# A change to a kernel

A Trainium2 kernel in raw Bass. Each change is traced through the code before it is run; then its result is given, and at the end why.

## The inputs

From the reference program:

~~~python
D_MODEL = 1024
BATCH = 1
SEQ = 128
DEPTH = 4
DEC_BATCH = 1
DEC_SEQ = 256
PAST_LEN = 128
GRID_W = 64
N_MIXERS = 3
N_GMLP_LAYERS = (DEPTH + 2) // 3
N_SSD_LAYERS = (DEPTH + 1) // 3
N_HGRN_LAYERS = DEPTH // 3
ALPHA = (2.0 * DEPTH) ** 0.25
BETA = (8.0 * DEPTH) ** -0.25
LN_EPS = 1e-5
GMLP_CHUNK = 128
GMLP_WIDTH = 2 * D_MODEL
GMLP_GROUPS = 8
GMLP_GROUP_DIM = GMLP_WIDTH // GMLP_GROUPS
SSD_INNER = 2 * D_MODEL
SSD_HEADDIM = 64
SSD_HEADS = SSD_INNER // SSD_HEADDIM
SSD_GROUPS = 4
SSD_STATE = 128
SSD_CONV = 3
SSD_CHUNK = 128
SSD_CONV_DIM = SSD_INNER + 2 * SSD_GROUPS * SSD_STATE
SSD_IN_DIM = SSD_INNER + SSD_CONV_DIM + 2 * SSD_HEADS
HGRN_HEADS = 8
HGRN_KDIM = 128
HGRN_VDIM = D_MODEL // HGRN_HEADS
HGRN_KW = HGRN_HEADS * HGRN_KDIM
HGRN_VW = HGRN_HEADS * HGRN_VDIM
HGRN_CHUNK = 64
HGRN_IN_DIM = 3 * HGRN_KW + 2 * HGRN_VW
N_EXPERTS = 16
N_EXPERT_GROUPS = 4
EXPERTS_PER_GROUP = N_EXPERTS // N_EXPERT_GROUPS
TOP_K = 2
D_EXPERT = 256
~~~

The reference program's inputs, by name, type and shape:

~~~text
x_prompt: float32 [1, 128, 1024]
x_sample: float32 [1, 256, 1024]
state_ssd: float32 [1, 1, 2, 32, 64, 128]
state_hgrn: float32 [1, 1, 2, 8, 128, 128]
c: float32 [1, 1024]
c_ctx: float32 [1024]
w_mod: float32 [4, 1024, 6144]
b_mod: float32 [4, 6144]
ln_g: float32 [4, 2, 1024]
ln_b: float32 [4, 2, 1024]
gmlp_w_in: float32 [2, 1024, 4096]
gmlp_ln_g: float32 [2, 2048]
gmlp_ln_b: float32 [2, 2048]
gmlp_w_s: float32 [2, 8, 128, 128]
gmlp_b_s: float32 [2, 8, 128]
gmlp_w_out: float32 [2, 2048, 1024]
ssd_w_in: float32 [1, 1024, 5184]
ssd_conv_w: float32 [1, 3, 3072]
ssd_conv_b: float32 [1, 3072]
ssd_dt_bias: float32 [1, 2, 32]
ssd_a_log: float32 [1, 2, 32]
ssd_d_skip: float32 [1, 32]
ssd_norm_g: float32 [1, 2048]
ssd_w_out: float32 [1, 2048, 1024]
hgrn_w_in: float32 [1, 1024, 5120]
hgrn_lb_logits: float32 [4, 2, 1024]
hgrn_norm_g: float32 [1, 128]
hgrn_w_out: float32 [1, 1024, 1024]
moe_w_router: float32 [1024, 16]
moe_b_router: float32 [16]
moe_w_gu: float32 [4, 16, 1024, 512]
moe_w_down: float32 [4, 16, 256, 1024]
~~~

## The kernel

This version passes the check below. Parts that the changes do not touch are left out, as marked.

~~~python
import math
from contextlib import ExitStack
import concourse.bass as bass
import numpy as np
from concourse import mybir
F32 = mybir.dt.float32
F32R = mybir.dt.float32r
U32 = mybir.dt.uint32
I32 = mybir.dt.int32
BF16 = mybir.dt.bfloat16
ALU = mybir.AluOpType
ACT = mybir.ActivationFunctionType
AX = mybir.AxisListType
P = 128
# ... lines 15 to 17 left out
T = LC + LS
NT = T // P
# ... lines 20 to 29 left out
HH = 8
LEVELS = 7
# ... lines 32 to 96 left out
    slots, fills, before, held, count, narrow, i = [], [], [], {}, [0] * RING, 0, 0
# ... lines 98 to 121 left out
def trunk(nc, A, O):
# ... lines 123 to 135 left out
    with ctx:
# ... lines 137 to 161 left out
        ident = fixed("ident", [P, P])
# ... lines 163 to 256 left out
        hq = ar("hq", [P, HH, T], F32, 0)
        span = HH * T
        hk_flat = ar("hk", [P, 2 * span + P], F32, 12)
        hf_flat = ar("hf", [P, 2 * span + P], F32, 36)
        hk, hf = [a[:, 0:2 * span].rearrange("p (d h t) -> p d h t", d=2, h=HH) for a in (hk_flat, hf_flat)]
        hoh = ar("hoh", [P, HH, T], F32R, 12)
        hol = ar("hol", [P, HH, T], F32R, 24)
        hv = ar("hv", [P, NT, D], F32, 60)
        lvl = ar("lvl", [P, LEVELS, P], U32, 72)
        uws = [ar("uw0", [P, 2, T], F32, 76), ar("uw1", [P, 2, T], F32, 79), ar("uw2", [P, 2, T], F32, 85.75)]
        att = yr("att", [P, T], F32, 10)
        hs0 = yr("hs0", [P, 2, HH, P], F32, 0)
# ... lines 269 to 277 left out
        hrt = ar("hrt", [P, NT, HH], F32, 83)
        hrr = ar("hrr", [P, NT, HH], F32, 83.25)
        ps = ctx.enter_context(nc.psum_tensor("ps", [P, 8, 512], F32))
        def bank(b):
            return ps[:, b, 0:T]
        raw_in = [sem(f"raw_in{i}") for i in range(RING)]
        hst_out = [sem(f"hst_out{d}") for d in range(2)]
        names = """cols_in x_in consts_set hi_ready lo_ready sub_done w_sub wq_ready mac_step pe_mod_used mod_row mod_summed mod_read cond_ready
# ... lines 286 to 294 left out
            hgrn_in q_evac f_act k_ready f_ln scan_ready vi_evac u_sub u_exp uw_ready lv_done lv_read
            kh_exp kh_ready khT_done khT_read hst_done hs1_ready qe_exp qe_ready o_done o_read
            hms_done hstd rr_ready bc_done g_evac hg_act gated hon_ready hoh_ready hol_ready hmask_set conv_pad st_out edec_ready lb_act lb_vec""".split()
        S = {n: sem(n) for n in names}
# ... lines 299 to 302 left out
        def _(sp):
            def load(c, src):
# ... lines 305 to 316 left out
                fill(c, src)
            def fill(c, src):
                dst = ring[:, slot_of[c], :].rearrange("p (k n) -> p k n", k=src.shape[1])
                sp.dma_start(dst, src).then_inc(raw_in[slot_of[c]], 16)
# ... lines 321 to 335 left out
            for j in range(START_MODS):
                load_mod(0, j // 2 + MOD_GROUP * (j % 2))
                if j == 3:
                    sp.dma_start(x[:, :, :], A["x_t"]).then_inc(S["x_in"], 16)
                    sp.dma_start(h32[:, :, 0:LS], A["pos_t"]).then_inc(S["x_in"], 16)
                    sp.dma_start(ident[:, :], A["masks"][:, 0:P]).then_inc(S["x_in"], 16)
                    sp.dma_start(le0[:, :], A["masks"][:, P:2 * P]).then_inc(S["const_in"], 16)
                    sp.dma_start(wrt[:, :, :], A["w_router"].rearrange("(k p) e -> p k e", p=P)).then_inc(S["router_in"], 16)
            for l in range(DEPTH):
# ... lines 345 to 380 left out
                else:
# ... lines 382 to 384 left out
                    sp.dma_start(lvl[:, :, :], A["levels"]).then_inc(S["hgrn_in"], 16)
# ... lines 386 to 397 left out
                for what, j in moe_order(l):
# ... lines 399 to 401 left out
                    w, e = divmod(j, EG)
# ... lines 403 to 406 left out
                    one = slice(w * EG + e, w * EG + e + 1) if w < NG else bass.ds(first[w] + e, 1)
# ... lines 408 to 412 left out
            for d in range(2):
                sp.wait_ge(hst_out[d], 16 * HH)
# ... lines 415 to 425 left out
        def toks(t):
            return slice(t * P, (t + 1) * P)
        def act_ssd(act, l, feed):
            for j in range(24):
# ... lines 430 to 443 left out
                if j == 3:
                    act.wait_ge(S["acs_done"], 3)
                    act.activation(acst[:, :, :].rearrange("p t n -> p (t n)"), bank(6), ACT.Copy).then_inc(S["dt_act"], 1)
# ... lines 447 to 457 left out
            for n in range(15):
                act.wait_ge(S["xpose_done"], n + 1)
                t, g = divmod(n, 5)
                dst = xt[:, t, g * 512:(g + 1) * 512] if g < 4 else bt[:, t, :]
                act.activation(dst, ps[:, 4 + n % 4, :], ACT.Copy).then_inc(S["xpose_read"], 1)
            for g in range(SG_):
                act.wait_ge(S["cb_done"], g + 1)
                act.activation(cb[:, :, :].rearrange("p t n -> p (t n)"), bank(6 + g % 2), ACT.Copy).then_inc(S["cb_read"], 1)
# ... lines 466 to 494 left out
            for j in range(17):
                if j % 2 == 0 and j < 8:
                    feed(sb((l, "z"), SCAN_Z + j // 2) + 3)
                if j % 2 == 0 and 2 <= j < 10:
# ... lines 499 to 502 left out
                    act.activation(szt[:, f % 2, :], bank(f % 4), ACT.Silu).then_inc(S["z_act"], 1)
# ... lines 504 to 512 left out
            act.activation(srr[:, :], bank(6), ACT.Sqrt, bias=eps[:, 0:1], scale=0.5).then_inc(S["rms_std"], 1)
            for m in range(8):
                feed(sb((l, "out"), 2 * m + 2) + 3)
        def pool_ssd(pool, l, feed):
            pool.memset(stg[:, :, :], 0.0).then_inc(S["conv_pad"], 1)
            feed(sb((l, "z")) + 3)
            for u in range(24):
                if (u % 6) // 2:
# ... lines 521 to 524 left out
                    pool.tensor_tensor(e, e,
                                       bc[:, 4 + g, toks(t)].unsqueeze(1).to_broadcast([P, 8, P]), ALU.mult).then_inc(S["ce_ready"], 1)
                if u % 6 and z_of(u - 1) is not None:
                    feed(sb((l, "z"), z_of(u - 1)) + 3)
            for j in range(16):
                feed(sb((l, "z"), min(SCAN_Z + j // 2, 15)) + 3)
                pool.wait_ge(S["syh_ready"], j + 1)
                pool.tensor_tensor(syl[:, j, :], sgy[:, j % 2, :], syh[:, j, :].bitcast(F32), ALU.subtract).then_inc(S["syl_ready"], 1)
        def pe_ssd(pe, l, claim, release, full, by_token, out_tiles, product, row_blocks, full_block):
# ... lines 534 to 536 left out
            def dt_block(k):
                w = slice(k * P + 64, (k + 1) * P)
                for t in range(NT):
                    o = ps[:, 4, t * 64:(t + 1) * 64]
                    pe.matmul(o, hh[:, k, toks(t)], whi[:, (nth[s] + 1) % SPL, w], start=(k + t == 0), stop=False)
                    pe.matmul(o, hl[:, k, toks(t)], whi[:, (nth[s] + 1) % SPL, w], start=False, stop=False)
                    ins = pe.matmul(o, hh[:, k, toks(t)], wlo[:, (nth[s] + 1) % SPL, w], start=False, stop=(k == KD - 1 and t == NT - 1))
                return ins
            first = [(0, dt_block, 2)]
            for j in range(2):
                pe.wait_ge(S["lo_ready"], nth[sb((l, "xs"), j)] + 1)
                claim(j, "stage_ready", j + 1)
                first.append((j, full_block(sb((l, "xs"), j), bank(j)), 1))
            row_blocks(l, *first)
            for j in range(24):
                s = sb((l, "xs"), j)
                pe.wait_ge(S["lo_ready"], nth[s] + 1)
                if j >= 2:
                    claim(j % 4, "stage_ready", j + 1)
                    full(s, bank(j % 4), hh, hl)
# ... lines 557 to 568 left out
                if j == 2:
                    pe.wait_ge(S["dt_vec"], 4)
                    claim(6, "dt_vec", 5)
                    for t in range(NT):
                        for o in (0, 64):
                            ins = pe.matmul(ps[o:o + 64, 6, toks(t)], acs[:, t, :], ident[:, :], start=True, stop=True)
                    ins.then_inc(S["acs_done"], 1)
            pe.wait_ge(S["dt_act"], 5)
            for n in range(15):
                t, g = divmod(n, 5)
                pe.wait_ge(S["xbc_ready"], 4 * g + 4)
                claim(4 + n % 4, "xpose_read", n + 1)
                for i in range(4):
                    src = xs[:, 4 * g + i, toks(t)] if g < 4 else bc[:, i, toks(t)]
                    ins = pe.transpose(ps[:, 4 + n % 4, i * P:(i + 1) * P], src, ident[:, :])
                ins.then_inc(S["xpose_done"], 1)
            pe.wait_ge(S["xbc_ready"], 24)
            def sums(u, first):
                t, h0 = (u % 6) // 2, (u // 6) * 8 + (u % 2) * 4
                for d in range(2):
                    for r in range(4):
                        h = d * 32 + h0 + r
                        ins = pe.matmul(ps[:, 2 * (u % 2) + d, r * P:(r + 1) * P], pick[:, h:h + 1].to_broadcast([P, P]),
# ... lines 592 to 600 left out
            def differ(u):
# ... lines 602 to 604 left out
                for d in range(2):
                    b = ps[:, 2 * (u % 2) + d, :].rearrange("p (r n) -> p r n", r=4)
                    c = d * 32 + h0
                    pe.matmul(b, acst[:, t, :], drop[:, c:c + 4].unsqueeze(2).to_broadcast([P, 4, P]), start=True, stop=False)
                    pe.matmul(b, ident_r[:, :], lim_r[:, d, :].unsqueeze(1).to_broadcast([P, 4, P]), start=False, stop=False)
                sums(u, False).then_inc(S["diff_done"], 1)
            def z_half(f, part):
# ... lines 612 to 615 left out
                for k in range(4 * part, 4 * part + 4):
                    w = slice(k * P, (k + 1) * P)
                    ins = product(bank(4 + f % 2), whi[:, nth[s] % SPL, w], wlo[:, nth[s] % SPL, w], hh[:, k, :], hl[:, k, :],
# ... lines 619 to 621 left out
            for g in range(SG_):
# ... lines 623 to 625 left out
                for t in range(NT):
                    ins = pe.matmul(ps[:, 6 + g % 2, toks(t)], bc[:, g, toks(t)], bc[:, 4 + g, toks(t)], start=True, stop=True)
# ... lines 628 to 642 left out
                for u in range(6 * g, 6 * g + 6):
# ... lines 644 to 659 left out
                    for r in range(4):
                        o = ps[64 * (r % 2):64 * (r % 2) + 64, 6 + u % 2, (r // 2) * P:(r // 2 + 1) * P]
                        hc = slice((4 * q + r) * SP_, (4 * q + r + 1) * SP_)
# ... lines 663 to 671 left out
            def squares(j):
                pe.wait_ge(S["gsq_ready"], j + 1)
                pe.matmul(bank(6), mean_d[:, :], ssq[:, j % 2, :], start=(j == 0),
                          stop=(j == 15)).then_inc(S["rms_done"], 1)
            claim(6, "rms_std", 1)
            for j in range(16):
                if j % 2 == 0 and j < 8:
# ... lines 679 to 682 left out
                    full(s, bank(f % 4), hh, hl)
# ... lines 684 to 688 left out
        def dve_ssd(dve, l, link, start_residual, residual, out_chunk_mods, mod_take):
            w3 = lambda n: dtw[:, n, :].rearrange("p (t h) -> p t h", t=NT)
            dve.wait_ge(S["sub_done"], nth[sb((l, "dt"))] + 2)
            link(dve.tensor_tensor(w3(0), ps[:, 4, 0:NT * 64].rearrange("p (t h) -> p t h", t=NT),
                                   c_("dtb", 0, 64).unsqueeze(1).to_broadcast([P, NT, 64]), ALU.add))
# ... lines 694 to 699 left out
            link(dve.tensor_tensor(dtw[:, 5, :], dtw[:, 2, :], dtw[:, 5, :], ALU.subtract))
# ... lines 701 to 705 left out
            dve.scalar_tensor_tensor(out=dta[:, :, :], in0=dt[:, :, :], scalar=-1.0,
                                     in1=ea[:, :].unsqueeze(1).to_broadcast([P, NT, 64]), op0=ALU.mult,
# ... lines 708 to 710 left out
            dve.tensor_tensor(dend[:, :, :].rearrange("p t h -> p (t h)"), ps[:, 5, 0:NT * 64],
                              acs[:, :, :].rearrange("p t h -> p (t h)"), ALU.subtract).then_inc(S["dt_vec"], 1)
# ... lines 713 to 716 left out
            link(dve.tensor_copy(ident_r[:, :], ident[:, :]))
            link(dve.tensor_tensor(pick[:, :], ident[:, 0:64], ident[:, 64:P], ALU.add))
            link(dve.tensor_scalar(drop[:, :], pick[:, :].bitcast(F32), -1.0, None, ALU.mult))
            for j in range(24):
                if j == 3:
                    dve.wait_ge(S["dt_act"], 6)
                    dve.tensor_tensor(acst[64:P, :, :].rearrange("p t n -> p (t n)"), bank(6)[64:P, :],
                                      acst[64:P, :, :].rearrange("p t n -> p (t n)").bitcast(F32), ALU.subtract).then_inc(S["dt_vec"], 1)
# ... lines 725 to 732 left out
            heads = lambda a, t, d, g: a[:, t, d * 32 + 8 * g:d * 32 + 8 * g + 8].unsqueeze(2).to_broadcast([P, 8, SP_])
            by_head = lambda a: a.rearrange("p (h w) -> p h w", w=SP_)
            def y_out(u):
                t, g, q = (u % 6) // 2, u // 6, u % 2
                dve.wait_ge(S["ydone"], u + 1)
                for i in range(2):
                    f = 4 * g + 2 * q + i
                    ins = dve.scalar_tensor_tensor(out=xs[:, f, toks(t)], in0=xs[:, f, toks(t)], scalar=c_("dskip", f),
# ... lines 741 to 796 left out
            for m in range(KD):
                out_chunk_mods(l, m, 1)
                dve.wait_ge(S["sub_done"], nth[sb((l, "out"), 2 * m + 1)] + 1)
                link(dve.tensor_tensor(sout[:, m % 2, :], bank(m % 4), srr[:, :], ALU.mult))
# ... lines 801 to 803 left out
        def act_hgrn(act, l, feed):
# ... lines 805 to 807 left out
            for j in range(8):
# ... lines 809 to 811 left out
                act.activation(hq[:, j, :], bank(j % 4), ACT.Copy).then_inc(S["q_evac"], 1)
            for j in range(16):
# ... lines 814 to 816 left out
                act.activation(hk[:, j // 8, j % 8, :], bank(j % 4), ACT.Sigmoid).then_inc(S["f_act"], 1)
# ... lines 818 to 828 left out
            def head_over(h):
                act.wait_ge(S["o_done"], h + 1)
                act.activation(hq[:, h, :], bank(2), ACT.Copy)
                act.activation(hk[:, 1, h, :], bank(2), ACT.Square).then_inc(S["o_read"], 1)
            def key_decay(h, i):
# ... lines 834 to 838 left out
                act.activation(hkh[:, n % 2, :], hf[:, d, h, toks(t)], ACT.Exp, scale=-1.0,
# ... lines 840 to 852 left out
                act.wait_ge(S["stout_read"], 2 * SG_ + 2 * h + j + 1)
                act.dma_start(O["n_hgrn"][:, j, h, :], hsto[j][:, :]).then_inc(hst_out[j], 16)
            for i in range(4):
                key_decay(0, i)
            state_out(0, 0)
            state_out(0, 1)
            for h in range(HH):
                more = h + 1 < HH
                for j in range(LEVELS):
# ... lines 862 to 868 stand in the diff
                            act.wait_ge(S["sub_done"], nth[sb((l, "g"), h - 1)] + 1)
                            act.activation(hf[:, 0, h - 1, :], bank(GATE_BANK), ACT.Copy).then_inc(S["g_evac"], 1)
                        state_decay(h)
                    if j < 4 and more:
                        key_decay(h + 1, j)
                    if j == 2:
                        if h:
                            head_over(h - 1)
                        act.activation(hqe[:, :, :], hf[:, :, h, LC:T], ACT.Exp).then_inc(S["qe_exp"], 1)
# ... lines 878 to 881 left out
            for j in range(HH - 1):
                act.activation(hf[:, 0, j, :], hf[:, 0, j, :], ACT.Silu).then_inc(S["hg_act"], 1)
            head_over(HH - 1)
            act.wait_ge(S["hms_done"], 1)
            act.activation(hrt[:, :, :], ps[:, 2, SUM_COL:SUM_COL + NT * HH].rearrange("p (t h) -> p t h", h=HH), ACT.Sqrt, bias=eps[:, 0:1],
                           scale=1.0 / P).then_inc(S["hstd"], 1)
            act.wait_ge(S["sub_done"], nth[sb((l, "g"), HH - 1)] + 1)
            act.activation(hf[:, 0, HH - 1, :], bank(GATE_BANK), ACT.Silu).then_inc(S["hg_act"], 1)
            for d in range(2):
                act.wait_ge(hst_out[d], 16 * HH)
            for j in range(HH):
# ... lines 893 to 899 left out
        def halves(a, j):
            return a.rearrange("p (b two n) -> p b two n", two=2, n=1 << j)
        def two_rows(a, start, stride):
            return a[:, start:start + 2 * stride].rearrange("p (two y) -> p two y", two=2)
        def blocks(a, x, j):
            return a[:, :, x:x + T].rearrange("p two (b x) -> p b two x", x=2 << j)[:, :, :, 0:1 << j]
        def paired(a, h, j):
            return blocks(two_rows(a, 0, span + (1 << j)), h * T, j)
        def crossed(h, j):
            hw = 1 << j
            start = max(0, (h + 1) * T + 2 * hw - span)
            return blocks(two_rows(hf_flat, start, span - hw)[:, ::-1, :], h * T + hw - start, j)
        def border(h, j, rev=False):
            a = two_rows(hf_flat, 0, span + 1)
            a = a[:, ::-1, :] if rev else a
            a = a[:, :, h * T + (1 << j) - 1:(h + 1) * T:2 << j].rearrange("p two b -> p b two")
# ... lines 916 to 923 stand in the diff
            pool.memset(hmask[:, :].rearrange("p (t n) -> p t n", t=NT)[:, :, 0:1], 0.0).then_inc(S["hmask_set"], 1)
            feed(sb((l, "g")) + 3)
# ... lines 926 to 936 stand in the diff
                h, j = divmod(n, LEVELS)
# ... lines 938 to 944 stand in the diff
                    pool.tensor_tensor(hqe[:, :, :], hqe[:, :, :], hq[:, h, LC:T].unsqueeze(1).to_broadcast([P, 2, LS]),
                                       ALU.mult).then_inc(S["qe_ready"], 1)
                if h and j == LEVELS - 1:
                    feed(sb((l, "g"), h) + 3)
            for j in range(8):
                pool.wait_ge(S["hoh_ready"], j + 1)
                pool.tensor_tensor(hol[:, j, :], hon[:, j % 2, :], hoh[:, j, :].bitcast(F32), ALU.subtract).then_inc(S["hol_ready"], 1)
        def pe_hgrn(pe, l, claim, release, full, by_token, out_tiles, mod_sum, product, row_blocks, full_block):
            first = []
            for part, n, name in (("q", 8, "q_evac"), ("f", 16, "f_act")):
                for j in range(n):
# ... lines 956 to 958 left out
                    if part == "q" and j < 4:
                        first.append((max(0, j - 1), full_block(s, bank(j)), 1))
                        if j == 3:
                            row_blocks(l, *first)
                    else:
                        full(s, bank(j % 4), hh, hl)
# ... lines 965 to 979 left out
            def gate_step(h, k):
# ... lines 981 to 985 left out
                w = slice(k * P, (k + 1) * P)
                ins = product(bank(GATE_BANK), whi[:, nth[s] % SPL, w], wlo[:, nth[s] % SPL, w], hh[:, k, :], hl[:, k, :], k == 0, k == KD - 1)
                if k == KD - 1:
                    ins.then_inc(S["sub_done"], 1)
            def square_sums(h):
                pe.wait_ge(S["o_read"], h + 1)
                for t in range(NT):
                    c = SUM_COL + t * HH + h
                    ins = pe.matmul(ps[:, 2, c:c + 1], hk[:, 1, h, toks(t)], ones[:, 0:1], start=True, stop=True)
                if h == HH - 1:
                    ins.then_inc(S["hms_done"], 1)
            def turn(h, i):
# ... lines 998 to 1001 left out
                pe.transpose(ps[:, 4 + n % 2, 0:P], hkh[:, n % 2, :], ident[:, :]).then_inc(S["khT_done"], 1)
            def state(h, i):
                n, (t, d) = 4 * h + i, STATES[i]
                pe.wait_ge(S["khT_read"], n + 1)
                if i >= 2:
                    pe.wait_ge(S["stout_read"], 2 * SG_ + 2 * h + i - 1)
                elif h:
                    pe.wait_ge(S["hs1_ready"], 2 * h - 1 + i)
# ... lines 1010 to 1016 stand in the diff
                    pe.wait_ge(S["o_read"], h)
                hc = slice(h * P, (h + 1) * P)
                for t in range(NT):
                    o = ps[:, 2, toks(t)]
                    ins = pe.matmul(o, hv[:, t, hc], att[:, toks(t)], start=True, stop=(t == 0))
                    if t:
                        pe.matmul(o, hs0[:, 0, h, :] if t == 1 else hs1[:, 0, :], hqe[:, 0, toks(t - 1)], start=False, stop=False)
                        ins = pe.matmul(o, hs1[:, 1, :] if t == 1 else hs0[:, 1, h, :], hqe[:, 1, toks(t - 1)], start=False, stop=True)
                ins.then_inc(S["o_done"], 1)
            for i in range(4):
                turn(0, i)
                if i:
                    state(0, i - 1)
# ... lines 1030 to 1043 stand in the diff
                    output(h - 1)
                gate_step(h, j)
                if j == 4 and h:
                    square_sums(h - 1)
                if h + 1 < HH:
                    if 2 <= j <= 5:
                        turn(h + 1, j - 2)
                    if 4 <= j <= 5:
                        state(h + 1, j - 4)
                    if j == 7:
# ... lines 1054 to 1060 stand in the diff
            for h in range(HH):
                claim(h % 4, "hon_ready", h + 1)
                for t in range(NT):
                    ins = pe.matmul(ps[:, h % 4, toks(t)], hrr[:, t, h:h + 1].to_broadcast([P, P]), ident[:, :], start=True, stop=True)
                ins.then_inc(S["bc_done"], 1)
            out_tiles(l, hoh, hol, 1, "hol_ready", 0)
        def dve_hgrn(dve, l, link, start_residual, residual, out_chunk_mods, mod_take, mod_chunk):
            lg = lambda i: c_("lbl", 16 * i, 16)
            e = lambda i: lbt2[:, 16 * i:16 * i + 16]
# ... lines 1070 to 1072 left out
            link(dve.tensor_tensor(lbt2[:, 0:64].rearrange("p (i c) -> p i c", i=DEPTH), c_("lbl", 0, 64).rearrange("p (i c) -> p i c", i=DEPTH),
                                   e(4).unsqueeze(1).to_broadcast([P, DEPTH, 16]), ALU.subtract))
# ... lines 1075 to 1082 left out
            link(dve.tensor_tensor(e(4), e(4), e(0), ALU.subtract))
            link(dve.tensor_scalar(e(5), e(4), -1.0, 1.0, ALU.mult, ALU.add))
            for j in range(16):
# ... lines 1086 to 1090 left out
                f, k = hf[:, j // 8, j % 8, :], hk[:, j // 8, j % 8, :]
# ... lines 1092 to 1102 left out
            def key(h, i):
                n, (t, d) = 4 * h + i, STATES[i]
                dve.wait_ge(S["kh_exp"], n + 1)
                dve.tensor_tensor(hkh[:, n % 2, :], hkh[:, n % 2, :], hk[:, d, h, toks(t)], ALU.mult).then_inc(S["kh_ready"], 1)
            def key_turned(h, i):
                n = 4 * h + i
                dve.wait_ge(S["khT_done"], n + 1)
                if n >= 2:
                    dve.wait_ge(S["hst_done"], n - 1)
                dve.tensor_copy(hkt[:, n % 2, :], ps[:, 4 + n % 2, 0:P]).then_inc(S["khT_read"], 1)
            def carry(h, i):
                t, d = STATES[i]
                dve.wait_ge(S["edec_ready"], 2 * h + i - 1)
                dve.wait_ge(S["hst_done"], 4 * h + i + 1)
# ... lines 1117 to 1163 stand in the diff
                    if 3 <= j <= 6:
                        key_turned(h + 1, j - 3)
                    if 1 <= j <= 4:
                        key(h + 1, j - 1)
                pick(g)
            for j in range(HH):
                if j == HH - 1:
                    dve.wait_ge(S["hstd"], 1)
                    dve.reciprocal(hrr[:, :, :], hrt[:, :, :]).then_inc(S["rr_ready"], 1)
                dve.wait_ge(S["hg_act"], j + 1)
                dve.wait_ge(S["o_read"], j + 1)
                dve.tensor_tensor(hq[:, j, :], hq[:, j, :], hf[:, 0, j, :], ALU.mult).then_inc(S["gated"], 1)
            for j in range(HH):
# ... lines 1177 to 1180 left out
                dve.scalar_tensor_tensor(out=hon[:, j % 2, :], in0=hq[:, j, :], scalar=c_("hng", 0), in1=bank(j % 4), op0=ALU.mult,
# ... lines 1182 to 1184 left out
            for m in range(KD):
                out_chunk_mods(l, m, 2)
                dve.wait_ge(S["sub_done"], nth[sb((l, "out"), m)] + 1)
                residual(l, m, bank(m % 4), 16)
# ... lines 1189 to 1211 left out
        def _(act):
# ... lines 1213 to 1222 left out
            def layer_norm(q, last=False):
# ... lines 1224 to 1227 left out
                act.activation(std[:, :], bank(5), ACT.Sqrt, bias=eps[:, 0:1]).then_inc(S["std_ready"], 1)
# ... lines 1229 to 1238 left out
            def gmlp(l):
# ... lines 1240 to 1253 left out
                for j in range(16):
# ... lines 1255 to 1259 left out
                    act.activation(gu[:, j % 4, :], bank(j % 4), ACT.Gelu).then_inc(S["u_evac"], 1)
# ... lines 1261 to 1328 left out
        def _(pool):
            fed = [0]
            def low(n):
                s0 = order_of[n]
                pool.wait_ge(S["hi_ready"], n + 1)
                pool.tensor_tensor(split_sub(wlo, s0), raw_sub(s0), split_sub(whi, s0).bitcast(F32),
                                   ALU.subtract).then_inc(S["lo_ready"], 1)
# ... lines 1336 to 1340 left out
            def hidden_low(n):
                for k in range(KD):
                    pool.wait_ge(S["hh_ready"], 8 * n + k + 1)
                    pool.tensor_tensor(hl[:, k, :], h32[:, k, :], hh[:, k, :].bitcast(F32),
                                       ALU.subtract).then_inc(S["hl_ready"], 1)
            def gmlp(l):
                u = l // 3
                for j in range(16):
                    feed(min(sb((l, "u"), j) + 6, sb((l, "u"), 15) + 3))
                    pool.wait_ge(S["sh_ready"], 16 * u + j + 1)
                    pool.tensor_tensor(gsl[:, j, :], gs32[:, j % 2, :], gsh[:, j, :].bitcast(F32),
                                       ALU.subtract).then_inc(S["sl_ready"], 1)
# ... lines 1353 to 1368 left out
            pool.tensor_tensor(below[:, :], le0[:, :], ident[:, :], ALU.subtract).then_inc(S["below_set"], 1)
# ... lines 1370 to 1382 left out
        def _(pe):
# ... lines 1384 to 1392 left out
            def full(s0, out, rhi, rlo, k0=0, first=True, last=True, arrives=None):
                for k in range(KD):
                    w = slice(k * P, (k + 1) * P)
# ... lines 1396 to 1400 left out
            def by_token(s0, outs, arrives=None):
                pair = lambda w, k: w[:, nth[s0] % SPL:nth[s0] % SPL + 2, k * P:(k + 1) * P]
                outs = [o.rearrange("p (a n) -> p a n", a=2) for o in outs]
                for k in range(KD):
                    if arrives is not None:
                        pe.wait_ge(S["hl_ready"], 8 * arrives + k + 1)
                    for t in range(NT):
                        tk = slice(t * P, (t + 1) * P)
# ... lines 1409 to 1421 left out
            def full_block(s0, out):
                def block(k):
                    w = slice(k * P, (k + 1) * P)
                    return product(out, whi[:, nth[s0] % SPL, w], wlo[:, nth[s0] % SPL, w], hh[:, k, :], hl[:, k, :], k == 0, k == KD - 1)
                return block
            def token_block(s0, outs):
                pair = lambda w, k: w[:, nth[s0] % SPL:nth[s0] % SPL + 2, k * P:(k + 1) * P]
                outs = [o.rearrange("p (a n) -> p a n", a=2) for o in outs]
                def block(k):
                    for t in range(NT):
                        pe.matmul(outs[t], hh[:, k, toks(t)], pair(whi, k), start=(k == 0), stop=False)
                        pe.matmul(outs[t], hl[:, k, toks(t)], pair(whi, k), start=False, stop=False)
                        ins = pe.matmul(outs[t], hh[:, k, toks(t)], pair(wlo, k), start=False, stop=(k == KD - 1))
                    return ins
                return block
            def mod_sum(group, columns=range(2 * KD)):
# ... lines 1438 to 1440 left out
                for c in columns:
                    j, v = divmod(c, 2)
# ... lines 1443 to 1455 left out
            def mod_turn(group):
                pe.wait_ge(S["mod_row"], PE_GROUPS.index(group) + 1)
                claim(7, "mod_read", group + 1)
                for j in range(KD):
                    ins = pe.transpose(ps[:, 7, 2 * j:2 * j + 2], mrow[0:2, j * P:(j + 1) * P], ident[0:2, 0:2])
                ins.then_inc(S["mod_summed"], 1)
            def mean_step(q, k):
# ... lines 1463 to 1465 left out
                ins = pe.matmul(bank(6), mean_d[:, :], y[:, k, :], start=(k == 0), stop=(k == KD - 1))
                if k == KD - 1:
                    ins.then_inc(S["mean_done"], 1)
            def variance(q, group=None):
                claim(5, "std_ready", q + 1)
                for k in range(3):
# ... lines 1472 to 1477 left out
                    ins = pe.matmul(bank(5), mean_d[:, :], sq[:, k, :], start=(k == 0), stop=(k == 2))
                ins.then_inc(S["var_done"], 1)
            def out_tiles(l, rhi, rlo, halves, ready, count):
                q = 2 * l
                for m in range(KD):
                    claim(m % 4, "y_ready", 8 * q + m + 1)
                    for h in range(halves):
                        s = sb((l, "out"), halves * m + h)
                        pe.wait_ge(S["lo_ready"], nth[s] + 1)
                        full(s, bank(m % 4), rhi, rlo, 8 * h, h == 0, h == halves - 1, None if m else (ready, count + 8 * h))
# ... lines 1488 to 1492 left out
            def gmlp(l):
# ... lines 1494 to 1514 left out
                for j in range(16):
# ... lines 1516 to 1518 left out
                    full(s, bank(j % 4), hh, hl)
# ... lines 1520 to 1534 left out
            def experts(l):
# ... lines 1536 to 1538 left out
                def to_tokens(half):
                    for t in range(NT):
                        i = NT * half + t
                        claim(i % 4, "tlo_ready", 2 * NT * l + i + 1)
                        for k in range(4):
                            ins = pe.transpose(ps[:, i % 4, k * P:(k + 1) * P], h32[:, 4 * half + k, toks(t)], ident[:, :])
# ... lines 1545 to 1548 left out
                for k in range(KD):
                    pe.wait_ge(S["h32_ready"], 8 * q + k + 1)
                    for t in range(NT):
                        ins = pe.matmul(ps[:, 4 + t, 0:NE], h32[:, k, toks(t)], wrt[:, k, :], start=(k == 0), stop=(k == KD - 1))
# ... lines 1553 to 1586 left out
                pe.matmul(bank(6), ones[:, :], dslot[:, :, :].rearrange("p t n -> p (t n)"), start=True, stop=True).then_inc(S["srow_done"], 1)
# ... lines 1588 to 1590 left out
                def hidden_over(s):
# ... lines 1592 to 1596 left out
                    for i in range(2):
                        ins = pe.transpose(ps[:, 2, (s % 2) * DE + i * P:(s % 2) * DE + (i + 1) * P], hid[:, s % 2, i * P:(i + 1) * P], ident[:, :])
                    ins.then_inc(S["hidt_done"], 1)
                def gate_up(s):
                    w, e = divmod(s, EG)
# ... lines 1602 to 1611 left out
                def down(s):
                    w, e = divmod(s, EG)
# ... lines 1614 to 1634 left out
                for m in range(KD):
                    claim(m % 3, "y_ready", 8 * q + m + 1)
                    for w in range(NW):
                        if m == 0:
                            pe.wait_ge(S["olo_ready"], 2 * (NW * l + w + 1))
                        pe.matmul(bank(m % 3), ohi[:, w, m * P:(m + 1) * P], back[:, w, :], start=(w == 0), stop=False)
                        ins = pe.matmul(bank(m % 3), olo[:, w, m * P:(m + 1) * P], back[:, w, :], start=False, stop=(w == NW - 1))
# ... lines 1642 to 1666 left out
        def _(dve):
# ... lines 1668 to 1688 left out
            def mod_take(group):
                l, g = divmod(group, 6)
                dve.wait_ge(S["mod_summed"], group + 1)
                dve.tensor_tensor(mods[:, l % 2, 8 * g:8 * g + 8, :], ps[:, 7, 0:16].rearrange("p (j c) -> p j c", c=2),
                                  c_("bmod", 48 * l + 8 * g, 8).unsqueeze(2).to_broadcast([P, 8, 2]), ALU.add).then_inc(S["mod_read"], 1)
# ... lines 1694 to 1697 left out
            def prepare_scale(l, which):
                par, sc, sh = (l % 2, 32, 24) if which == 0 else ((l + 1) % 2, 8, 0)
                dve.wait_ge(S["mod_read"], 6 * l + 5 + (6 if which else 0))
                g = c_("lng", (2 * l + which) * 8, 8).unsqueeze(2).to_broadcast([P, KD, 2])
                b = c_("lnb", (2 * l + which) * 8, 8).unsqueeze(2).to_broadcast([P, KD, 2])
# ... lines 1703 to 1706 left out
            def modulate(src, k):
                for c, a, b in SEGS:
                    ins = dve.tensor_scalar(h32[:, k, a:b], src[:, k, a:b], cmod[:, 0, k, c:c + 1], cmod[:, 1, k, c:c + 1],
                                            ALU.mult, ALU.add)
                ins.then_inc(S["h32_ready"], 1)
            def layer_norm(q, last=False):
# ... lines 1713 to 1716 left out
                for j in range(4):
                    dve.tensor_tensor(y[:, 2 * j:2 * j + 2, :], y[:, 2 * j:2 * j + 2, :],
                                      bank(6).unsqueeze(1).to_broadcast([P, 2, T]), ALU.subtract).then_inc(S["diff_ready"], 1)
# ... lines 1720 to 1737 left out
            def residual(l, m, src, g_tile):
                for c, a, b in SEGS:
                    ins = dve.scalar_tensor_tensor(out=y[:, m, a:b], in0=src[:, a:b], scalar=mods[:, l % 2, g_tile + m, c:c + 1],
                                                   in1=y[:, m, a:b], op0=ALU.mult, op1=ALU.add)
                ins.then_inc(S["y_ready"], 1)
            def gmlp(l):
# ... lines 1744 to 1755 left out
                for t in range(NT):
                    dve.wait_ge(S["gstd_done"], 3 * u + t + 1)
                    link(dve.reciprocal(grs[:, t, 1:2], grs[:, t, 0:1]))
                    dve.tensor_scalar(gv[:, t, :], gv[:, t, :], gmv[:, t, 0:1], grs[:, t, 1:2], ALU.subtract,
# ... lines 1760 to 1765 left out
                for j in range(16):
# ... lines 1767 to 1770 left out
                    dve.scalar_tensor_tensor(out=gat[:, :].rearrange("p (t n) -> p t n", t=NT),
                                             in0=bank(4 + j % 2).rearrange("p (t n) -> p t n", t=NT),
                                             scalar=c_("glng", 16 * u + j),
                                             in1=gct[:, j % 2, :].unsqueeze(1).to_broadcast([P, NT, P]),
# ... lines 1775 to 1782 left out
                for m in range(KD):
                    out_chunk_mods(l, m, 1)
                    dve.wait_ge(S["sub_done"], nth[sb((l, "out"), 2 * m + 1)] + 1)
                    residual(l, m, bank(m % 4), 16)
                    for group in sums_after(l, m):
                        mod_take(group)
            def route(l):
# ... lines 1790 to 1795 left out
                link(dve.tensor_tensor(v(1), v(0), c_("brout", 0, 16).unsqueeze(1).to_broadcast([P, NT, NE]), ALU.add))
# ... lines 1797 to 1800 left out
                def first_max(src, tmp, key, n, out):
                    wide = lambda a: a.unsqueeze(2).to_broadcast([P, NT, n])
                    link(dve.tensor_reduce(one(tmp), src, AX.X, ALU.max))
                    link(dve.tensor_tensor(out, src, wide(one(tmp)), ALU.is_equal))
                    link(dve.tensor_tensor(out, out, c_(key, 0, n).unsqueeze(1).to_broadcast([P, NT, n]), ALU.mult))
# ... lines 1806 to 1818 left out
                link(dve.tensor_tensor(row(2), row(1), row(0), ALU.subtract))
                link(dve.scalar_tensor_tensor(out=row(2), in0=row(2), scalar=float(P), in1=gover[:, :], op0=ALU.mult, op1=ALU.add))
                link(dve.scalar_tensor_tensor(out=sv(3), in0=rank, scalar=P - 0.5, in1=row(2).unsqueeze(1).to_broadcast([P, NT, NG]),
                                              op0=ALU.is_gt, op1=ALU.mult))
                link(dve.tensor_tensor(sv(3), sv(3), rank, ALU.add))
                link(dve.tensor_tensor(sv(3), sv(3), gbase[:, :].unsqueeze(1).to_broadcast([P, NT, NG]), ALU.add))
# ... lines 1825 to 1833 left out
                dve.tensor_tensor(dslot[:, :, :], ident[:, :].unsqueeze(1).to_broadcast([P, NT, P]),
                                  slot[:, :].unsqueeze(2).to_broadcast([P, NT, P]), ALU.mult).then_inc(S["dslot_ready"], 1)
# ... lines 1836 to 1854 left out
                dve.tensor_tensor(cw8[:, :, EG:2 * EG], sv(6), cw8[:, :, 0:EG].bitcast(F32), ALU.subtract).then_inc(S["cw_ready"], 1)
            def tokens_low(l, i):
                dve.wait_ge(S["thi_ready"], 2 * NT * l + i + 1)
                a = slice((i // NT) * 512, (i // NT) * 512 + 512)
                dve.tensor_tensor(tlo[:, i % NT, a], ps[:, i % 4, :], thi[:, i % NT, a].bitcast(F32), ALU.subtract).then_inc(S["tlo_ready"], 1)
            def experts(l):
# ... lines 1861 to 1867 left out
                dve.tensor_copy(srow[:, :], bank(6)).then_inc(S["srow_ready"], 1)
                dve.wait_ge(S["cws_ready"], l + 1)
                def window_low(w):
                    for h in range(2):
                        dve.wait_ge(S["ohi_ready"], 2 * (NW * l + w) + h + 1)
                        dve.tensor_tensor(olo[:, w, 512 * h:512 * h + 512], ps[:, OUT_BANKS[w % 2][h], :],
                                          ohi[:, w, 512 * h:512 * h + 512].bitcast(F32), ALU.subtract).then_inc(S["olo_ready"], 1)
# ... lines 1875 to 1948 left out
def kernel(**inputs):
# ... lines 1950 to 1962 left out
    mask, levels = masks()
# ... lines 1964 to 1988 left out
~~~

## The check

Each version is built for the chip and then run in the instruction-level simulator with its race detector on. The run must end, and the outputs must be finite and agree with the reference within bounds. A version can fail by a data race, a semaphore race, a deadlock, NaN or inf, wrong values, a read of memory that it has not written, or a refusal by the build. The simulator fills memory that was never written with NaN and refuses most reads of bytes that still belong to an earlier tile. The race detector takes semaphore waits and drains, with what follows from them, as order. Queue order serves between TensorE's matmuls and transposes, except in the row-tile case below; on another engine it does not order a compute instruction's write after an earlier compute instruction's read, whatever the distance. It also counts as data races, when nothing orders them, two engines on one PSUM bank and 32-partition quadrant, reads included; two matmuls from different row tiles of one tiling mode into one bank and quadrant; and two Pool instructions in which different Q7 cores both read or both write the same 16 partitions, the cores being counted from each operand's start partition. A wait on an engine's compute instruction covers its earlier compute instructions. Most reads of SBUF or PSUM bytes last written under another tensor's name are refused, padding included.

## Change 1, to the kernel above

~~~diff
--- before.py
+++ after.py
@@ -862,7 +862,7 @@
                     n = LEVELS * h + j
                     act.wait_ge(S["u_sub"], n + 1)
                     act.wait_ge(S["w_sub"], n + 1)
-                    uw = uw_slot(HL * h + j + 1)
+                    uw = uw_slot(n)
                     act.activation(uw[:, :, :], uw[:, :, :], ACT.Exp).then_inc(S["u_exp"], 1)
                     if j == 0:
                         if h:
@@ -916,8 +916,13 @@
             return a.unsqueeze(3).to_broadcast([P, T // (2 << j), 2, 1 << j])
         HL = LEVELS + 1
         NS = HH * HL
-        def uw_slot(n):
-            return uws[n % 3]
+        JOINT = 3
+        def uw_slot(m):
+            return uws[m % 3]
+        def step_of(m):
+            return HL * (m // LEVELS) + m % LEVELS
+        def pick_of(g):
+            return (HL - JOINT + 1) * (g // HL) + max(0, g % HL - JOINT + 1)
         def pool_hgrn(pool, l, feed):
             pool.memset(hmask[:, :], 1.0).then_inc(S["hmask_set"], 1)
             pool.wait_ge(S["hmask_set"], 1)
@@ -926,11 +931,10 @@
             pool.wait_ge(S["scan_ready"], 16)
             pool.wait_ge(S["q_evac"], 8)
             def decay(n):
-                h, j = divmod(n, LEVELS)
-                g = HL * h + j + 1
-                if g >= 3:
-                    pool.wait_ge(S["lv_done"], g - 2)
-                out = uw_slot(g)[:, 1, :].rearrange("p (b two x) -> p b two x", two=2, x=1 << j)
+                h, j = n // LEVELS, LEVELS - 1 - n % LEVELS
+                if n >= 3:
+                    pool.wait_ge(S["lv_done"], step_of(n - 3) + 1)
+                out = uw_slot(n)[:, 1, :].rearrange("p (b two x) -> p b two x", two=2, x=1 << j)
                 pool.tensor_tensor(out, crossed(h, j), border(h, j, True), ALU.subtract).then_inc(S["w_sub"], 1)
             decay(0)
             for n in range(LEVELS * HH):
@@ -938,7 +942,7 @@
                 if n + 1 < LEVELS * HH:
                     decay(n + 1)
                 pool.wait_ge(S["u_exp"], n + 1)
-                W = uw_slot(HL * h + j + 1)[:, 1, :]
+                W = uw_slot(n)[:, 1, :]
                 pool.tensor_tensor(W, W, hq[:, h, :], ALU.mult).then_inc(S["wq_ready"], 1)
                 if j == 4:
                     pool.wait_ge(S["qe_exp"], h + 1)
@@ -1010,7 +1014,7 @@
                 pe.matmul(ps[:, 6 + n % 2, 0:P], hkt[:, n % 2, :], hv[:, t, h * P:(h + 1) * P], start=True,
                           stop=True).then_inc(S["hst_done"], 1)
             def output(h):
-                pe.wait_ge(S["lv_read"], HL * (h + 1))
+                pe.wait_ge(S["lv_read"], pick_of(HL * (h + 1)))
                 pe.wait_ge(S["qe_ready"], h + 1)
                 pe.wait_ge(S["hs1_ready"], 2 * h + 2)
                 if h:
@@ -1030,14 +1034,21 @@
             state(0, 3)
             for n in range(NS):
                 h, j = divmod(n, HL)
-                pe.wait_ge(S["uw_ready"], n + 1)
-                if j:
-                    pe.wait_ge(S["wq_ready"], LEVELS * h + j)
-                if n >= 2:
-                    pe.wait_ge(S["lv_read"], n - 1)
-                for t in range(NT):
-                    rhs = uw_slot(n)[:, 1, toks(t)] if j else hq[:, h, toks(t)]
-                    ins = pe.matmul(ps[:, n % 2, toks(t)], uw_slot(n)[:, 0, toks(t)], rhs, start=True, stop=True)
+                if j < LEVELS:
+                    pe.wait_ge(S["uw_ready"], LEVELS * h + j + 1)
+                    pe.wait_ge(S["wq_ready"], LEVELS * h + j + 1)
+                    U, W = uw_slot(LEVELS * h + j)[:, 0, :], uw_slot(LEVELS * h + j)[:, 1, :]
+                if pick_of(n) >= 2 and not 0 < j < JOINT:
+                    pe.wait_ge(S["lv_read"], pick_of(n) - 1)
+                width = P >> j if j < JOINT else P
+                for c in range(0, T, width):
+                    t, r = divmod(c, P)
+                    o, cut = ps[r:r + width, pick_of(n) % 2, c:c + width], slice(c, c + width)
+                    if j < LEVELS:
+                        ins = pe.matmul(o, U[:, cut], W[:, cut], start=True, stop=True)
+                    else:
+                        pe.matmul(o, hk[:, 0, h, cut], hq[:, h, cut], start=True, stop=False)
+                        ins = pe.matmul(o, hk[:, 1, h, cut], hq[:, h, cut], start=False, stop=True)
                 ins.then_inc(S["lv_done"], 1)
                 if j == 0 and h:
                     state(h, 3)
@@ -1054,7 +1065,7 @@
                         state(h + 1, 2)
             output(HH - 1)
             square_sums(HH - 1)
-            for b, v in ((0, ("lv_read", 64)), (1, ("lv_read", 64)), (2, ("hstd", 1)), (3, ("hg_act", HH)),
+            for b, v in ((0, ("lv_read", pick_of(NS))), (1, ("lv_read", pick_of(NS))), (2, ("hstd", 1)), (3, ("hg_act", HH)),
                          (4, ("khT_read", 32)), (5, ("khT_read", 32)), (6, ("hs1_ready", 16)), (7, ("hs1_ready", 16))):
                 release[b] = (S[v[0]], v[1])
             pe.wait_ge(S["rr_ready"], 1)
@@ -1117,47 +1128,46 @@
                 dve.scalar_tensor_tensor(out=hs1[:, d, :], in0=hs0[:, d, h, :], scalar=hed[:, d:d + 1], in1=ps[:, 6 + i % 2, 0:P],
                                          op0=ALU.mult, op1=ALU.add).then_inc(S["hs1_ready"], 1)
             def produce(g):
-                h, j = divmod(g, HL)
-                if j:
-                    if g >= 3:
-                        dve.wait_ge(S["lv_done"], g - 2)
-                    out = uw_slot(g)[:, 0, :].rearrange("p (b two x) -> p b two x", two=2, x=1 << (j - 1))
-                    dve.tensor_tensor(out, border(h, j - 1), paired(hf_flat, h, j - 1), ALU.subtract).then_inc(S["u_sub"], 1)
+                h, j = g // LEVELS, LEVELS - 1 - g % LEVELS
+                if g >= 3:
+                    dve.wait_ge(S["lv_done"], step_of(g - 3) + 1)
+                out = uw_slot(g)[:, 0, :].rearrange("p (b two x) -> p b two x", two=2, x=1 << j)
+                dve.tensor_tensor(out, border(h, j), paired(hf_flat, h, j), ALU.subtract).then_inc(S["u_sub"], 1)
             def complete(g):
-                h, j = divmod(g, HL)
-                out = uw_slot(g)[:, 0, :]
-                if j:
-                    dve.wait_ge(S["u_exp"], LEVELS * h + j)
-                    out = out.rearrange("p (b two x) -> p b two x", two=2, x=1 << (j - 1))
-                    dve.tensor_tensor(out, out, paired(hk_flat, h, j - 1), ALU.mult).then_inc(S["uw_ready"], 1)
-                else:
-                    if g >= 3:
-                        dve.wait_ge(S["lv_done"], g - 2)
-                    dve.tensor_tensor(out, hk[:, 0, h, :], hk[:, 1, h, :], ALU.add).then_inc(S["uw_ready"], 1)
+                h, j = g // LEVELS, LEVELS - 1 - g % LEVELS
+                out = uw_slot(g)[:, 0, :].rearrange("p (b two x) -> p b two x", two=2, x=1 << j)
+                dve.wait_ge(S["u_exp"], g + 1)
+                dve.tensor_tensor(out, out, paired(hk_flat, h, j), ALU.mult).then_inc(S["uw_ready"], 1)
             a3 = att[:, :].rearrange("p (t n) -> p t n", t=NT)
             def pick(g):
                 h, j = divmod(g, HL)
+                if j < JOINT - 1:
+                    return
                 dve.wait_ge(S["lv_done"], g + 1)
-                dve.wait_ge(S["lv_read"], g)
-                src = bank(g % 2).rearrange("p (t n) -> p t n", t=NT)
-                if j == 0:
+                dve.wait_ge(S["lv_read"], pick_of(g))
+                src = bank(pick_of(g) % 2).rearrange("p (t n) -> p t n", t=NT)
+                if j == JOINT - 1:
                     if h:
                         dve.wait_ge(S["o_done"], h)
-                    ins = dve.tensor_tensor(a3, src, ident[:, :].unsqueeze(1).to_broadcast([P, NT, P]), ALU.mult)
+                    ins = dve.tensor_copy(a3, src)
                 else:
-                    ins = dve.copy_predicated(a3, lvl[:, j - 1, :].unsqueeze(1).to_broadcast([P, NT, P]), src)
+                    mask = lvl[:, LEVELS - 1 - j, :] if j < LEVELS else ident[:, :].bitcast(U32)
+                    ins = dve.copy_predicated(a3, mask.unsqueeze(1).to_broadcast([P, NT, P]), src)
                 ins.then_inc(S["lv_read"], 1)
             for i in range(4):
                 key(0, i)
                 key_turned(0, i)
+            produce(0)
             produce(1)
             complete(0)
             for g in range(NS):
                 h, j = divmod(g, HL)
-                if g + 2 < NS:
-                    produce(g + 2)
-                if g + 1 < NS:
-                    complete(g + 1)
+                m = LEVELS * h + j
+                if j < LEVELS:
+                    if m + 2 < LEVELS * HH:
+                        produce(m + 2)
+                    if m + 1 < LEVELS * HH:
+                        complete(m + 1)
                 if j in (1, 2):
                     carry(h, j + 1)
                 if h + 1 < HH:
~~~

### Trace

1. Inventory, in the diff's order.
- `act_hgrn`: `uw = uw_slot(n)`, with n = 7h + j. The ring index now counts levels only.
- Helpers: `JOINT = 3`, `step_of(m)` (level to step of 8 per head), `pick_of(g)` = 6h + max(0, j − 2).
- Pool `decay`: level order reversed, and the wait on `lv_done` is now `step_of(n - 3) + 1`. The W multiply uses `uw_slot(n)`.
- PE `output`: waits `lv_read` at `pick_of(HL * (h + 1))`.
- PE main loop: levels first, the diagonal at j = 7. Steps j = 0, 1, 2 share one bank with block widths 128, 64, 32. The diagonal becomes two accumulating matmuls on `hk`.
- Bank release counts for banks 0 and 1: `pick_of(NS)`.
- DVE `produce`, `complete`, `pick` and the driving loop: no diagonal sum in the ring, no pick at j = 0 and 1, the `o_done` wait moved to j = 2, `ident` used as the last mask.

2. Ring slots. Level m uses slot m % 3, and `produce(m)` and `decay(m)` wait for the PE step of level m − 3. For m = 3 that is `step_of(0) + 1` = 1. For m = 7 it is `step_of(4) + 1` = 5. For m = 9 it is `step_of(6) + 1` = 7. For m = 55 it is `step_of(52)` = 8·7 + 3 = 59, so 60. PE waits `uw_ready` and `wq_ready` at 7h + j + 1 before reading. Each reuse therefore follows all readers, ACT's exponential included.

3. Banks. `pick_of` gives 6h for j = 0, 1, 2 (bank 0), then 6h+1 to 6h+5 for j = 3 to 7 (banks 1, 0, 1, 0, 1). At h = 1, j = 0 PE waits `lv_read` ≥ 5, which includes the pick of (0, 6), the last reader of bank 0. At j = 3 it waits 6, which includes the pick of (0, 7) in bank 1. Within j = 0, 1, 2 only PE touches bank 0 until `pick` at j = 2 waits `lv_done` at g + 1. No conflict arises. The release value is `pick_of(64)` = 48 = 8 heads × 6 picks.

4. Do the narrower blocks destroy needed data? `start=True` clears written-bits over bank × quadrants but leaves bytes alone, as the Trainium skill says of PSUM. Level 6 fills 128 × 128, level 5 rewrites the 64-wide diagonal blocks, level 4 the 32-wide ones. What remains outside each block is the coarser level's part. Nothing accumulates across these groups. All matmuls contract over 128 partitions, so the row tile is the same and only the column tile moves to 0, 32, 64, 96, the starts the TensorE page names. Values hold.

5. The masks. j = 3 takes `lvl[:, 3, :]` and j = 6 takes `lvl[:, 0, :]`, matching level 6 − j. `ident[:, :].bitcast(U32)` gives nonzero bits on the diagonal. The diagonal pair accumulates `hk[:,0]` and `hk[:,1]` against `hq`, closing each column range before the next opens it. `head_over(h)` overwrites `hq` and `hk[:,1]` only after `o_done` h + 1, which follows the diagonal matmul on PE. That closes.

6. The gate write `hf[:, 0, h - 1, :]` at ACT (h, 0): it follows the waits on `u_sub` and `w_sub` at 7h + 1, which cover DVE's and Pool's reads of head h − 1. That holds in the new order too.

7. The moved wait. In the old `pick`, j = 0 held `dve.wait_ge(S["o_done"], h)`, at DVE step 8h. It stood before everything DVE did at step 8h + 1. Now `if j < JOINT - 1: return` skips steps 8h and 8h + 1, and the wait comes in `pick` at step 8h + 2. What else leaned on it?

8. `carry(h, 2)` runs at DVE step 8h + 1 (`if j in (1, 2): carry(h, j + 1)`), and writes `hs1[:, d, :]`. `output(h - 1)` on PE reads `hs1[:, 0, :]` and `hs1[:, 1, :]`, both directions, so whichever d `STATES[2]` gives is read. PE runs `output(h - 1)` at step 8h, after that step's `lv_done` increment and after `state(h, 3)`. Is the write ordered after the read?

9. Take h = 1, DVE step 9. `carry(1, 2)` waits `edec_ready` ≥ 3 and `hst_done` ≥ 7. The seventh `hst_done` is `state(1, 2)`, issued by PE at step 7 (`if j == 7`), before `output(0)`. The printed wait leading ACT to `state_decay(1)` at (1, 0) is `sub_done` for gate 0, from PE's `gate_step(0, 7)` at step 7, also earlier. The body of `state_decay` is left out; its printed consumer is `carry` through `hed`.

10. Earlier DVE waits. At step 8, `produce(9)` waits `lv_done` 7 and `complete(8)` waits `u_exp` 9. At step 9, `produce(10)` waits `step_of(7) + 1` = 9: the matmul of PE step 8, whose increment precedes `state(1, 3)` and `output(0)`. `complete(9)` waits `u_exp` 10, which ACT raises at (1, 2) before `head_over(0)` waits `o_done` 1. Pool's `decay(9)` waits only `lv_done` 7. None of these follows `output(0)`.

11. `carry(1, 3)`, one step later, sits behind `complete(10)`, which waits `u_exp` 11. ACT raises that at (1, 3), after its `o_done` wait in `head_over(0)`. That write is ordered, so only `carry(h, 2)` is exposed, for h = 1 to 7.

12. Deadlock: PE step 8 needs `uw_ready` 8, from `complete(7)` at DVE step 6, which needs `u_exp` 8. ACT issues that exponential before its gate wait on `sub_done`. The key path at (h, 3) runs likewise: `complete(7h + 3)` and `key(h + 1, 1)` at DVE j = 2 precede PE's `turn(h + 1, 1)`. No cycle shows in the printed lines.

13. Weighing: arithmetic, slots, banks and masks hold. The removed early `o_done` wait leaves DVE's write of `hs1` in `carry(h, 2)` unordered against TensorE's read of `hs1` in `output(h - 1)`, an SBUF write-after-read across engines. It can also spoil values, but the unordered pair is present on every schedule, so a data race on `hs1` is expected first, at head 1. The residual doubt is an unseen wait inside `state_decay`.

Verdict before the run: it fails with a data race (chance of passing: 9 in 100).

### Result

The version failed with a data race.

~~~text
RaceCondition: Single-core race (core 0)
WRITE(hs1_163) without proper synchronization with prior op READ(hs1_163) which is PE instruction #6067, but this WRITE is only synchronized with PE instructions through #6060.
Prior Instruction I-12855 :  PE Matmult out=[dt.float32@ps_set+1280:[[4096, 128], [1, 128]]] in=[dt.float32@hqe_160_set+128:[[512, 128], [1, 128]], dt.float32@hs1_163_set:[[256, 128], [1, 128]]] start_tensor_calc=False stop_tensor_calc=False tile_size=(128, 128) tile_position=(0, 0) 
Current Instruction I-19947 : DVE TensorScalarPtr wait:S[hst_done]>=7 out=[dt.float32@hs1_163_set:[[256, 128], [1, 128]]] in=[dt.float32@hs0_159_set+128:[[2048, 128], [1, 128]], dt.float32@hed_168_set:[[2, 128], [1, 1]], dt.float32@ps_set+3072:[[4096, 128], [1, 128]]] op0=AluOpType.mult reverse0=False op1=AluOpType.add reverse1=False apply_transpose=False is_tensor_scalar_addr=False is_scalar_tensor_tensor=True is_tensor_tensor_scan=False negate_second_output=False  update:S[hs1_ready]++1
~~~

## Trying a fix

Steps 7 to 9 found this. The WRITE of `hs1_163` with `hst_done` ≥ 7 is `carry(1, 2)`; PE READ #6067, at `ps_set+1280`, is `output(0)`, t = 2. DVE's ordering stops at #6060. `carry(h, 2)` needs `o_done` h itself, since `pick` waits later.

~~~diff
--- before.py
+++ after.py
@@ -1126,4 +1126,6 @@
                 dve.wait_ge(S["edec_ready"], 2 * h + i - 1)
                 dve.wait_ge(S["hst_done"], 4 * h + i + 1)
+                if h and i == 2:
+                    dve.wait_ge(S["o_done"], h)
                 dve.scalar_tensor_tensor(out=hs1[:, d, :], in0=hs0[:, d, h, :], scalar=hed[:, d:d + 1], in1=ps[:, 6 + i % 2, 0:P],
                                          op0=ALU.mult, op1=ALU.add).then_inc(S["hs1_ready"], 1)
~~~

`o_done` h follows every read of `hs1` in `output(h - 1)`, and `carry(h, 3)` comes later on DVE. Deadlock is the new risk: `output(h - 1)` needs `lv_read` 6h, `qe_ready` h and `hs1_ready` 2h, all from head h − 1, and PE step 8h needs level 7h, completed at DVE step 8h − 2. No cycle shows. A hidden second fault, in left-out lines or in the narrower blocks, remains the smaller doubt. Chance of passing: 88 in 100.

The patched version passed the check.

The pass confirms that `o_done` h closes the reported pair without a deadlock; the patched version was not run on a chip. This is a cure: `hs1` is not rewritten until `output(h - 1)` has read it. DVE gives up overlapping `carry(h, 2)`, and what follows it in step 8h + 1, with that output. The rest of the change stays. The `o_done` wait in `pick` now repeats one already made.

## Why change 1 failed

In the passing kernel `dve.wait_ge(S["o_done"], h)` stood in `pick` at j = 0, before DVE's step 8h + 1, and so protected the write.

The deciding rule comes from the Trainium skill's architecture page: engines run in parallel and synchronise only through semaphores. A chip could let DVE overwrite the state early and give wrong values; not run there.

The trace in hindsight. Steps 7 to 10 decided it and hold: the moved `o_done` wait, the exposed `carry(h, 2)`, and `lv_done` 9 as the strongest remaining wait.

The doubt about an unseen wait inside `state_decay` is settled: the checker found no order through it. The patched version's pass also supports, in the simulator, the closed checks on slots, banks, masks and deadlock in steps 2 to 6 and 12. Steps 9 and 13 noted the left-out body of `state_decay`. Step 10 did not note the left-out lines of `key_decay`, which ACT also runs at (1, 0) and (1, 1) before it raises `u_exp` 10; the checker found no order through them either.

To carry over. When a wait in an engine's loop is moved later or put behind an early return, list every access that engine makes between the old and new place, and check each against the accesses the wait covered, not only the write beside it. Check also each increment made there, since another engine may have taken its order from the wait through it.
